# A change to a kernel

A Trainium2 kernel in raw Bass. Each change is traced through the code before it is run; then its result is given, and at the end why.

## The inputs

From the reference program:

~~~python
D_MODEL = 1024
BATCH = 1
SEQ = 256
DEPTH = 2
HEAD_DIM = 64
H_SB = 4
H_FOX = 4
H_MLA = 4
H_DIL = 4
N_HEADS_OUT = H_SB + H_FOX + H_MLA + H_DIL
D_MIX = N_HEADS_OUT * HEAD_DIM
Q_BLOCK = 128
ROPE_THETA = 10000.0
MLA_Q_LORA = 256
MLA_KV_LORA = 128
MLA_NOPE = 64
MLA_ROPE = 32
MLA_V = HEAD_DIM
DIL_BRANCHES = ((128, 1), (512, 4), (2048, 16))
N_BR = len(DIL_BRANCHES)
N_SB = 3 * H_SB * HEAD_DIM
N_FOX = 3 * H_FOX * HEAD_DIM + H_FOX
N_MLA = MLA_Q_LORA + MLA_KV_LORA + MLA_ROPE
N_DIL = 3 * N_BR * H_DIL * HEAD_DIM
N_IN = N_SB + N_FOX + N_MLA + N_DIL
N_GROUPS = 4
EXPERTS_PER_GROUP = 4
N_EXPERTS = N_GROUPS * EXPERTS_PER_GROUP
TOP_K = 2
D_EXPERT = 512
MOE_BLOCK = 256
LN_EPS = 1e-5
RMS_EPS = 1e-6
D_FF = ((8 * D_MODEL // 3 + 127) // 128) * 128
FFN_HALF = 0.5
N_SUB = 3
ML_HEADS = 4
ML_QK = D_MODEL // 2
ML_V = D_MODEL
ML_DK = ML_QK // ML_HEADS
ML_DV = ML_V // ML_HEADS
ML_CHUNK = 64
ML_IN = 2 * ML_QK + 2 * ML_V + 2 * ML_HEADS
MB_EXPAND = 2
MB_GROUPS = 4
def setup_inputs(seed=0):
    out = dict(first_inputs(seed))
    for name, value in second_inputs(seed + 1).items():
        if name != "x":
            out[name + "_2"] = value
    return out
def setup_inputs(seed=0):
    import zlib
    import numpy as np
    out = dict(_drawn_inputs(seed))
    spreads = {}
    factors = {'b_forget': 3.361,
     'g_cq': 7.152,
     'g_ckv': 5.346,
     'g_head': 4.293,
     'b_group': 8.0,
     'b_expert': 8.0,
     'mb_conv_b_2': 8.0,
     'mb_D_2': 3.714}
    for name, (base, spread) in spreads.items():
        noise = np.random.default_rng([zlib.crc32(name.encode()), seed]).standard_normal(out[name].shape)
        drawn = base * np.exp(spread * noise) if base else spread * noise
        out[name] = __import__('jax').numpy.asarray(drawn.astype(out[name].dtype))
    for name, factor in factors.items():
        out[name] = (out[name] * factor).astype(out[name].dtype)
    return out
~~~

## The kernel

This version passes the check below. Parts that the changes do not touch are left out, as marked.

~~~python
from contextlib import ExitStack, contextmanager
import numpy as np
import concourse.bass as bass
from concourse import mybir
F32 = mybir.dt.float32
F32R = mybir.dt.float32r
ALU = mybir.AluOpType
ACT = mybir.ActivationFunctionType
AX = mybir.AxisListType.X
P = 128
RAW = 3
SPLIT = 2
PIECE = 2048
# ... lines 14 to 18 left out
    def at(self, more=0, times=1, per=1):
        value = times * ((self.count + more) // per)
        for i, n in self.around:
            value = i * (n * times // per) + value
        return value
    def add(self, n=1):
        self.count += n
TALLIES = ("raw", "piece", "proj", "tr_act", "tr_dve", "turn", "row", "y", "mlp", "pe_step",
           "act_step", "dve_step", "head", "group", "gathered", "block", "even", "odd", "fixed", "chunk", "ada", "over", "root")
class Tallies:
    def __init__(self):
        self.raw, self.piece, self.proj = Tally(), Tally(), Tally()
        self.tr_act, self.tr_dve, self.turn, self.row = Tally(), Tally(), Tally(), Tally()
# ... lines 32 to 36 left out
        self.all = (self.raw, self.piece, self.proj, self.tr_act, self.tr_dve, self.turn, self.row,
# ... lines 38 to 42 left out
    def add(self, **more):
        for name, n in more.items():
            self.all[TALLIES.index(name)].add(n)
    @contextmanager
    def loop(self, engine, n, per):
        before = self.counts()
# ... lines 49 to 60 left out
def shape_constants(S):
# ... lines 62 to 82 left out
    return {
# ... lines 84 to 90 left out
        "c_slot": np.broadcast_to(np.arange(512, dtype=np.float32), (P, 512)).copy(),
        "c_row": expert_rows(),
        "c_weight": sublayer_weights(),
        "c_rank": np.broadcast_to(16.0 - np.arange(16, dtype=np.float32), (P, 16)).copy(),
# ... lines 95 to 101 left out
def build(nc, A, out):
    S, D = A["x"].shape[1:]
    L = A["w_in"].shape[0]
    NT = S // P
    KD = D // P
    E, FE = A["w1"].shape[1], A["w1"].shape[3]
    DFF = A["ffn_w1_2"].shape[3]
    HD = 64
    ALPHA = (2.0 * L) ** 0.25
    N_IN = A["w_in"].shape[2]
# ... lines 112 to 114 left out
    MB_DI, MB_G, MB_H = 2048, 4, 32
# ... lines 116 to 118 left out
    with ctx:
        def sb(name, shape):
            return ctx.enter_context(nc.sbuf_tensor(name, shape, F32))
        def sem(name):
            return ctx.enter_context(nc.semaphore(name))
        def at(name, shape, dtype, where):
            return nc.alloc_sbuf_tensor_at(name, shape, dtype, offset=where)
# ... lines 126 to 129 left out
        ring = sb("ring", [P, RAW, PIECE])
        ring_at = nc.sbuf_base - 4 * RAW * PIECE
        w_hi = ctx.enter_context(nc.sbuf_tensor("w_hi", [P, SPLIT, PIECE], F32R))
        w_lo = ctx.enter_context(nc.sbuf_tensor("w_lo", [P, SPLIT, PIECE], F32R))
        assert nc.sbuf_base == ring_at + 4 * (RAW + 2 * SPLIT) * PIECE
        X = sb("X", [P, NT, D])
        Y = sb("Y", [P, NT, D])
        proj_all, proj_at = region("proj", NT * N_IN)
        feat_all, feat_at = region("feat", 28 * S)
        wide, wide_at = region("wide", 4096)
        heads_all, heads_at = region("heads", 6 * 384)
        temp = sb("temp", [P, 3072])
        kv_all, kv_at = region("kv", NT * 512)
        kv = kv_all[:, :].rearrange("p (t n) -> p t n", t=NT)
        proj = proj_all[:, :].rearrange("p (t n) -> p t n", t=NT)
        feat = feat_all[:, :].rearrange("p (b s) -> p b s", s=S)
        heads = heads_all[:, :].rearrange("p (b n) -> p b n", n=384)
        K4 = 4 * KD * S
        XTh = at("XTh", [P, KD, S], F32R, wide_at)
        XTl = at("XTl", [P, KD, S], F32R, wide_at + K4)
# ... lines 150 to 161 left out
        moe_w = at("moe_w", [P, RAW + 2 * SPLIT, PIECE], F32, ring_at)
        fixed_w = [moe_w[:, 2 * k:2 * k + 2, :] for k in range(3)]
        fixed_w.append(proj_all[:, 4096:4096 + 2 * PIECE].rearrange("p (a n) -> p a n", a=2))
        over_w = [moe_w[:, 6, :], temp[:, 0:PIECE], heads_all[:, 0:PIECE]]
# ... lines 166 to 172 left out
        moe_y = temp[:, 2048:3072].rearrange("p (a n) -> p a n", n=512)
# ... lines 174 to 182 left out
        ident = sb("ident", [P, P])
# ... lines 184 to 201 left out
        conv_w = sb("conv_w", [P, 4, 24])
# ... lines 203 to 217 left out
        ps = ctx.enter_context(nc.psum_tensor("ps", [P, 8, 512], F32))
        w_router = temp[:, 0:L * KD * 20].rearrange("p (l k n) -> p l k n", l=L, k=KD)
# ... lines 220 to 229 left out
        piece_done = sem("piece_done")
# ... lines 231 to 233 left out
        proj_act = sem("proj_moved_by_act")
        proj_dve = sem("proj_moved_by_dve")
# ... lines 236 to 251 left out
        stored = sem("stored")
        scores_ready = sem("scores_ready")
        logits_ready = sem("logits_ready")
        probs_ready = sem("probs_ready")
        probs_turned = sem("probs_turned")
        probsT_ready = sem("probsT_ready")
        output_ready = sem("output_ready")
        output_used = sem("output_used")
        ada_added = sem("ada_added")
# ... lines 261 to 266 stand in the diff
        weights_ready = sem("weights_ready")
        state_out = sem("state_out")
        state_used = sem("state_used")
        ones_set = sem("ones_set")
        pick_ready = sem("pick_ready")
        xh_ready = sem("xh_ready")
        xl_ready = sem("xl_ready")
        slots_ready = sem("slots_ready")
        gather_to_act = sem("gathered_for_act")
# ... lines 276 to 325 left out
        def load_piece(sp, t, source):
            slot = t.raw.count % RAW
            blocks, n = source.shape[1:]
            sp.wait_ge(raw_used, t.raw.at(1))
            sp.dma_start(ring[:, slot, 0:blocks * n].rearrange("p (k n) -> p k n", n=n),
                         source).then_inc(raw_ready[slot], 16)
            t.add(raw=1)
        def blocks_of(w):
            return w.rearrange("(k p) n -> p k n", p=P)
        def raw_arrived(eng, t, ahead):
            i = t.raw.count + ahead
            eng.wait_ge(raw_ready[i % RAW], t.raw.at(RAW + ahead, 16, RAW))
        def split_scalar(act, t, n=PIECE, raw_ahead=0):
            raw_arrived(act, t, t.ahead + raw_ahead)
            act.wait_ge(piece_done, t.piece.at(1 + t.ahead))
            i = (t.piece.count + t.ahead) % SPLIT
            j = (t.raw.count + t.ahead + raw_ahead) % RAW
            nc.scalar.copy(w_hi[:, i, 0:n], ring[:, j, 0:n]).then_inc(hi_ready, 1)
            t.ahead += 1
        def split_vector(dve, t, n=PIECE, raw_ahead=0):
            dve.wait_ge(hi_ready, t.piece.at(1 + t.ahead))
            i = (t.piece.count + t.ahead) % SPLIT
            j = (t.raw.count + t.ahead + raw_ahead) % RAW
            nc.vector.tensor_tensor(w_lo[:, i, 0:n], ring[:, j, 0:n], w_hi[:, i, 0:n].bitcast(F32),
                                    ALU.subtract).then_inc(raw_used, 1)
            t.ahead += 1
        def used(t):
            t.add(raw=1, piece=1)
            t.ahead -= 1
        def split_arrived(pe, t, raw_ahead=0):
            pe.wait_ge(raw_used, t.raw.at(RAW + 1 + raw_ahead))
        def parts(t, n):
            i = t.piece.count % SPLIT
            b = PIECE // n
            return tuple(w[:, i, 0:b * n].rearrange("p (k n) -> p k n", n=n) for w in (w_hi, w_lo))
        def product(out, stat, moving, start, stop):
            (sh, sl), (mh, ml) = stat, moving
            nc.tensor.matmul(out, sh, mh, start=start, stop=False)
            nc.tensor.matmul(out, sh, ml, start=False, stop=False)
            return nc.tensor.matmul(out, sl, mh, start=False, stop=stop)
        def products_ready(eng, t, more=1):
            eng.wait_ge(piece_done, t.piece.at(more + SPLIT))
        KH = KD // 2
        x_lhs = lambda b, tt: (XTh[:, b, tt * P:(tt + 1) * P], XTl[:, b, tt * P:(tt + 1) * P])
        def project_sync(sp, t, w, c0, widths):
            for n in widths:
                for k0 in range(0, w.shape[0], KH * P):
# ... lines 373 to 379 stand in the diff
                for k in range(depth):
                    split_arrived(pe, t)
                    wh, wl = parts(t, n)
                    for tt in range(NT):
                        for b in range(KH):
                            last = product(ps[:, 2 * (j % 2) + tt, 0:n], lhs(k * KH + b, tt),
                                           (wh[:, b, :], wl[:, b, :]),
                                           start=(k == 0 and b == 0), stop=(k == depth - 1 and b == KH - 1))
# ... lines 388 to 397 stand in the diff
                    if k < depth - 1:
                        if sizes:
                            split(eng, t, sizes.pop(0))
                        t.add(piece=0)
                    else:
                        if sizes:
                            split(eng, t, sizes.pop(0))
                        eng.wait_ge(piece_done, t.piece.at(1 + SPLIT + k))
                        take(j, ps[:, 2 * (j % 2) + tt, 0:n]).then_inc(proj_act if tt == 0 else proj_dve, 1)
# ... lines 407 to 412 stand in the diff
        def to_proj(eng, tt, c0, widths):
            starts = [c0 + sum(widths[:j]) for j in range(len(widths))]
            def take(j, src):
                dst = proj[:, tt, starts[j]:starts[j] + widths[j]]
                if tt == 0:
                    return nc.scalar.copy(dst, src)
                return nc.vector.tensor_copy(dst, src)
            return take
        def transpose_tensor(pe, t, groups):
            for g, blocks in enumerate(groups):
# ... lines 423 to 427 left out
                for n, c, src in blocks:
                    last = nc.tensor.transpose(ps[0:n, bank, c:c + src.shape[0]], src, ident[:, :])
# ... lines 430 to 435 left out
        def transposed_move_scalar(act, t, groups):
            for g, moves in enumerate(groups):
                if g % 2 == 0:
                    act.wait_ge(tr_to_act, t.tr_act.at(1))
                    for dst, n, c0, c1, scale in moves:
                        if scale is None:
                            last = nc.scalar.copy(dst, ps[0:n, 4, c0:c1])
                        else:
                            last = nc.scalar.activation(dst, ps[0:n, 4, c0:c1], ACT.Copy, scale=scale)
# ... lines 445 to 448 left out
        def transposed_move_vector(dve, t, groups):
            for g, moves in enumerate(groups):
                if g % 2 == 1:
                    dve.wait_ge(tr_to_dve, t.tr_dve.at(1))
                    for dst, n, c0, c1, scale in moves:
                        if scale is None:
                            last = nc.vector.tensor_copy(dst, ps[0:n, 5, c0:c1])
                        else:
                            last = nc.vector.tensor_scalar(dst, ps[0:n, 5, c0:c1], scale, None, ALU.mult)
# ... lines 458 to 461 left out
        def transposed(eng, t):
            eng.wait_ge(tr_act, t.tr_act.at(1))
            eng.wait_ge(tr_dve, t.tr_dve.at(1))
        def pairs(src, dst, blocks, scale=None):
            reads, moves = [], []
            for b in range(0, blocks, 2):
# ... lines 468 to 470 left out
                moves.append([(dst(x), src(x, 0).shape[1], (x - b) * S, (x - b + 1) * S,
                               scale(x) if scale else None) for x in got])
            return reads, moves
        def turn_groups(src, high, low, blocks, scale=None):
            reads, moves = [], []
            for b in range(0, blocks, 2):
                got = [x for x in (b, b + 1) if x < blocks]
                reads.append([((x - b) * S + tt * P, src(x, tt)) for x in got for tt in range(NT)])
                if scale is None:
# ... lines 480 to 482 left out
                else:
                    moves.append([(high[:, x, :], low[:, x, :], (x - b) * S, (x - b + 1) * S, scale(x))
                                  for x in got])
            return reads, moves
        def x_groups(buf):
            return turn_groups(lambda b, tt: buf[:, tt, b * P:(b + 1) * P], XTh, XTl, KD)
        def turn_tensor(pe, t, groups):
            for g, blocks in enumerate(groups):
                pe.wait_ge(turned_lo, t.turn.at(1))
                for c, src in blocks:
                    last = nc.tensor.transpose(ps[:, 4 + g % 2, c:c + P], src, ident[:, :])
                last.then_inc(turned, 1)
                t.add(turn=1)
            pe.wait_ge(turned_lo, t.turn.at(2))
        def turn_scalar(act, t, groups):
            for g, moves in enumerate(groups):
                act.wait_ge(turned, t.turn.at(1))
                for high, low, c0, c1, scale in moves:
                    src = ps[:, 4 + g % 2, c0:c1]
                    if scale is None:
                        last = nc.scalar.copy(high, src)
                    else:
                        last = nc.scalar.activation(high, src, ACT.Copy, scale=scale)
                last.then_inc(turned_hi, 1)
                t.add(turn=1)
        def turn_vector(dve, t, groups):
            for g, moves in enumerate(groups):
                dve.wait_ge(turned_hi, t.turn.at(1))
                for high, low, c0, c1, scale in moves:
                    src = ps[:, 4 + g % 2, c0:c1]
                    if scale is None:
                        last = nc.vector.tensor_tensor(low, src, high.bitcast(F32), ALU.subtract)
                    else:
                        last = nc.vector.scalar_tensor_tensor(low, src, scale, high.bitcast(F32), ALU.mult,
                                                              ALU.subtract)
                last.then_inc(turned_lo, 1)
                t.add(turn=1)
        def row_tensor(pe, t, layer, r, bank):
# ... lines 521 to 523 left out
            for h in range(2):
                last = nc.tensor.matmul(ps[:, bank + h, :],
                                        ident[:, r:r + 1].to_broadcast([P, P]),
# ... lines 527 to 530 left out
        def rsqrt_scalar(act, t, n):
# ... lines 532 to 534 left out
            nc.scalar.activation(rs[:, 2, 0:n], rs[:, 1, 0:n], ACT.Exp, scale=-0.5).then_inc(act_did, 1)
# ... lines 536 to 562 left out
        def softplus_scalar(act, t, n):
            act.wait_ge(dve_did, t.dve_step.at(1))
            nc.scalar.activation(small[:, 1, 0:n], small[:, 3, 0:n], ACT.Exp, scale=-1.0)
# ... lines 566 to 600 left out
        def up_sync(sp, t, w, n):
            if n == 512:
                load_piece(sp, t, blocks_of(w[0:KH * P, :]))
                load_piece(sp, t, blocks_of(w[KH * P:D, :]))
            else:
                load_piece(sp, t, blocks_of(w))
        def mlp_up_tensor(pe, t, n):
            for m in range(2):
                k = n // 256
                for i in range(k):
                    split_arrived(pe, t)
                    wh, wl = parts(t, n)
                    if m == 0 and i == 0:
                        pe.wait_ge(h_ready, t.mlp.at(1))
                    for tt in range(NT):
                        for b in range(KD // k):
                            last = product(ps[:, 2 * m + tt, 0:n], x_lhs(i * (KD // k) + b, tt),
                                           (wh[:, b, :], wl[:, b, :]), start=(i == 0 and b == 0),
                                           stop=(i == k - 1 and b == KD // k - 1))
                    last.then_inc(piece_done, 1)
                    t.add(raw=1, piece=1)
        def mlp_turn_tensor(pe, t, n):
            pe.wait_ge(h_ready, t.mlp.at(2))
            pe.wait_ge(hT_ready, t.mlp.at(1))
            for b in range(n // P):
                for tt in range(NT):
                    c = (b % 2) * S + tt * P
                    last = nc.tensor.transpose(ps[:, 4 + b // 2, c:c + P],
                                               mlp_h[:, tt, b * P:(b + 1) * P], ident[:, :])
            last.then_inc(hT_psum, 1)
            t.add(mlp=1)
        def mlp_down_tensor(pe, t, n):
            pe.wait_ge(hT_ready, t.mlp.at(1))
            for h in range(2):
                split_arrived(pe, t)
                wh, wl = parts(t, 512)
                for tt in range(NT):
                    pe.wait_ge(y_used, t.y.at(0, 2) + (tt + 1))
                    for b in range(n // P):
                        s = slice(tt * P, (tt + 1) * P)
                        last = product(ps[:, 6 + tt, :], (hTh[:, b, s], hTl[:, b, s]),
                                       (wh[:, b, :], wl[:, b, :]), start=(b == 0), stop=(b == n // P - 1))
                    if tt == 0:
                        last.then_inc(y_ready, 1)
                last.then_inc(piece_done, 1)
                t.add(y=1, raw=1, piece=1)
        def silu_scalar(act, t, n):
            act.wait_ge(piece_done, t.piece.at(n // 256 + SPLIT))
            act.wait_ge(h_ready, t.mlp.at(1))
            nc.scalar.activation(mlp_silu[:, :, 0:n], ps[:, 0:2, 0:n], ACT.Silu).then_inc(silu_done, 1)
        def mlp_turn_scalar(act, t, n):
            act.wait_ge(hT_psum, t.mlp.at(1))
            w = n // P
            nc.scalar.copy(hTh[:, 0:w, :].rearrange("p b s -> p (b s)"),
                           ps[:, 4:4 + w // 2, :].rearrange("p b n -> p (b n)")).then_inc(hT_hi, 1)
            t.add(mlp=1)
        def h_vector(dve, t, n):
            dve.wait_ge(silu_done, t.mlp.at(1))
            dve.wait_ge(piece_done, t.piece.at(2 * (n // 256) + SPLIT))
# ... lines 660 to 668 left out
        def y_vector(dve, t, h, weight, piece):
            for tt in range(NT):
                if tt == 0:
                    dve.wait_ge(y_ready, t.y.at(1))
                else:
                    dve.wait_ge(piece_done, t.piece.at(piece + SPLIT))
# ... lines 675 to 681 left out
        ADA_IN_HEADS = 28
        def ada_sync(sp, t, l, first, last):
            w = A["ada_w_2"][l].rearrange("(p k) n -> p k n", k=KD)
            by_row = w.rearrange("p k (i h n) -> p k h i n", h=2, n=512)
            for i in range(first, last):
                g, k = i // KD, i % KD
                if g < 4:
                    load_piece(sp, t, by_row[:, k, g % 2, 4 * (g // 2):4 * (g // 2) + 4, :])
                else:
                    load_piece(sp, t, w[:, 2 * k:2 * k + 2, 8 * D:9 * D])
        def ada_tensor(pe, t, first, last):
            for i in range(first, last):
# ... lines 694 to 697 left out
                piece = ring[:, t.raw.count % RAW, :].rearrange("p (a n) -> p a n", n=512)
                for q in range(4):
# ... lines 700 to 706 left out
                    done_ = nc.tensor.matmul(ps[32 * j:32 * j + 32, 7, :], c_wide[:, feature, at_column:at_column + 32],
                                             piece[:, q, :], start=start, stop=stop)
                done_.then_inc(raw_used, 1)
                t.add(raw=1)
                if k == KD - 1 or i == ADA_PIECES - 1:
                    t.add(ada=1)
        def ada_vector(dve, t, l, g):
            behind = 0 if KD * (g + 1) <= ADA_IN_HEADS else 2
            dve.wait_ge(raw_used, t.raw.at(RAW + min(KD * (g + 1), ADA_PIECES) + behind))
            parts_ = [(slice(0, P), g % 2)] if g < 4 else [(slice(32, 64), 0), (slice(64, 96), 1)]
# ... lines 717 to 721 left out
        def stage_sync(sp, t, w1, w3, w2, n):
            up_sync(sp, t, w1, n)
            up_sync(sp, t, w3, n)
            load_piece(sp, t, blocks_of(w2[:, 0:512]))
            load_piece(sp, t, blocks_of(w2[:, 512:D]))
            t.add(mlp=1, y=2, piece=2 * (n // 256) + 2)
# ... lines 728 to 731 left out
        def stage_scalar(act, t):
            split_scalar(act, t)
            silu_scalar(act, t, 512)
            for _ in range(5):
                split_scalar(act, t)
            for _ in range(6):
                used(t)
            t.add(y=2)
            mlp_turn_scalar(act, t, 512)
        def stage_vector(dve, t, weight):
            mlp_turn_vector(dve, t, 512)
            split_vector(dve, t)
            split_vector(dve, t)
            split_vector(dve, t)
            h_vector(dve, t, 512)
            split_vector(dve, t)
            y_vector(dve, t, 0, weight, 5)
            split_vector(dve, t)
            y_vector(dve, t, 1, weight, 6)
            split_vector(dve, t)
            for _ in range(6):
                used(t)
            t.add(mlp=1)
        STAGE = tuple(dict(raw=6, piece=6, mlp=1, y=2).get(n, 0) for n in TALLIES)
        def mlp_sync(sp, t, n, rest, w1, w3, w2, w1r, w3r, w2r):
            up_sync(sp, t, w1(0), 512)
            up_sync(sp, t, w3(0), 512)
            t.add(mlp=1, piece=4)
# ... lines 760 to 762 left out
            load_piece(sp, t, blocks_of(w2r[:, 0:512]))
            load_piece(sp, t, blocks_of(w2r[:, 512:D]))
            t.add(y=2, piece=2)
# ... lines 766 to 775 left out
        def mlp_scalar(act, t, n, rest):
            split_scalar(act, t)
# ... lines 778 to 828 left out
        def expert_sync(sp, t, l):
            sp.wait_ge(raw_used, t.raw.at(RAW))
            sp.dma_start(kv_all[:, 0:512], A["c_slot"]).then_inc(slots_ready, 16)
            sp.wait_ge(piece_done, t.piece.at(SPLIT))
# ... lines 833 to 859 left out
        def mod_pool(pool, o, c):
# ... lines 861 to 875 left out
            elif o == 2:
                pool.dma_start(mod_bias[here], mod_part(A["ada_b_2"], l, s)).then_inc(mod_in, 16)
# ... lines 878 to 933 left out
        def expert_tensor(pe, t):
# ... lines 935 to 965 left out
            def turn(f):
                pe.wait_ge(moe_h_done, t.fixed.at(f + 1))
                for q in range(2):
                    last = nc.tensor.transpose(ps[:, 4, (f % 2) * 256 + q * P:(f % 2) * 256 + (q + 1) * P],
                                               moe_h[:, f % 2, :].rearrange("p (c q) -> p q c", q=2)[:, q, :],
                                               ident[:, :])
                last.then_inc(moe_turned, 1)
# ... lines 973 to 1047 left out
        def expert_scalar(act, t):
            for _ in GROUPS:
                n = 64 * N_OVER if _ == 2 else 512
                for i in range(4):
                    act.wait_ge(gather_to_act, t.gathered.at(i + 1))
                    nc.scalar.copy(XG[_][:, 2 * i, 0:n], ps[:, 2, 0:n]).then_inc(gather_act, 1)
                t.add(group=1, gathered=4)
            def silu(f):
                act.wait_ge(up_done, t.fixed.at(f + 1))
                if f >= 2:
                    act.wait_ge(moe_h_done, t.fixed.at(f - 1))
                nc.scalar.activation(moe_silu[:, f % 2, :], ps[:, f % 2, 0:256], ACT.Silu).then_inc(moe_silu_done, 1)
            def store(f):
# ... lines 1061 to 1063 left out
                nc.scalar.copy(moe_y[:, f % 2, :], ps[:, 6 + f % 2, :]).then_inc(y_moved, 1)
# ... lines 1065 to 1068 left out
            def over_silu_(o):
# ... lines 1070 to 1072 left out
                nc.scalar.activation(over_silu[:, :], ps[:, 2, 0:256], ACT.Silu).then_inc(over_silu_done, 1)
            def over_store(o):
# ... lines 1075 to 1077 left out
                nc.scalar.copy(over_y, ps[:, 5, :]).then_inc(over_y_moved, 1)
# ... lines 1079 to 1094 left out
        def expert_vector(dve, t, l, first, second):
# ... lines 1096 to 1107 left out
            def move(g):
                n = 64 * N_OVER if GROUPS[g] == 2 else 512
                for i in range(4):
                    dve.wait_ge(gather_to_dve, t.gathered.at(4 * g + i + 1))
                    nc.vector.tensor_copy(XG[GROUPS[g]][:, 2 * i + 1, 0:n], ps[:, 3, 0:n]).then_inc(gather_dve, 1)
# ... lines 1113 to 1191 left out
        def attention_prepare_tensor(pe, t):
# ... lines 1193 to 1197 left out
            pe.wait_ge(raw_used, t.raw.at(RAW + 2))
# ... lines 1199 to 1210 left out
            for j, (b0, nb, n) in enumerate(((0, 2, 384), (2, 1, 512))):
                wh, wl = parts(t, n)
# ... lines 1213 to 1217 left out
                last.then_inc(piece_done, 1)
# ... lines 1219 to 1225 left out
        def attention_prepare_scalar(act, t, l):
# ... lines 1227 to 1244 left out
            for dst, n in ((q_mla[:, 0, :], 384), (kv[:, 0, :], 512)):
                products_ready(act, t)
                nc.scalar.copy(dst, ps[:, 0 if n == 384 else 2, 0:n]).then_inc(proj_act, 1)
# ... lines 1248 to 1269 left out
        def attention_prepare_vector(dve, t, l):
# ... lines 1271 to 1310 left out
            for dst, n in ((q_mla[:, 1, :], 384), (kv[:, 1, :], 512)):
                products_ready(dve, t)
                nc.vector.tensor_copy(dst, ps[:, 1 if n == 384 else 3, 0:n]).then_inc(proj_dve, 1)
# ... lines 1314 to 1412 left out
        def softmax_heads_tensor(pe, t):
# ... lines 1414 to 1435 left out
            def turn(i):
                pe.wait_ge(probs_ready, t.head.at(i + 1))
                if i >= 2:
                    pe.wait_ge(probsT_ready, t.head.at(i - 1))
                for c in range(3):
                    last = nc.tensor.transpose(ps[:, 2 + i % 2, c * P:(c + 1) * P],
                                               probs(i)[:, c * P:(c + 1) * P], ident[:, :])
                last.then_inc(probs_turned, 1)
# ... lines 1444 to 1459 left out
        def softmax_heads_scalar(act, t):
# ... lines 1461 to 1468 left out
            def move(i):
                act.wait_ge(probs_turned, t.head.at(i + 1))
                if i >= 2:
                    act.wait_ge(output_ready, t.head.at(i - 1))
                nc.scalar.copy(probsT(i), ps[:, 2 + i % 2, 0:384]).then_inc(probsT_ready, 1)
# ... lines 1474 to 1484 left out
                nc.vector.scalar_tensor_tensor(logits(i), ps[:, scores_bank(i), 0:384], HEADS[i]["scale"],
                                               masks[:, HEADS[i]["mask"], :], ALU.mult, ALU.add)
# ... lines 1487 to 1514 left out
        def attention_finish_tensor(pe, t, l):
            pe.wait_ge(raw_used, t.raw.at(RAW + 2))
# ... lines 1517 to 1523 left out
        def attention_finish_scalar(act, t, l):
# ... lines 1525 to 1533 left out
            nc.scalar.activation(temp[:, 0:2048], wide[:, 0:2048], ACT.Square).then_inc(act_did, 1)
# ... lines 1535 to 1538 left out
            def take(j, src):
                return nc.scalar.copy(Y[:, 0, j * 512:(j + 1) * 512], src)
            project_move(act, t, split_scalar, 0, OUT, take)
        def attention_finish_vector(dve, t, l):
            m, total = lse[:, 3, :], lse[:, 4, :]
            t.add(raw=ADA_IN_HEADS)
            dve.wait_ge(raw_used, t.raw.at(RAW))
# ... lines 1546 to 1592 left out
            def take(j, src):
                s = slice(j * 512, (j + 1) * 512)
                return nc.vector.scalar_tensor_tensor(Y[:, 1, s], X[:, 1, s], ALPHA, src, ALU.mult, ALU.add)
# ... lines 1596 to 1619 left out
        def route_scalar(act, t):
            turn_scalar(act, t, x_groups(X)[1])
            nc.scalar.copy(Xh[:, :, :, :], X[:, :, :].rearrange("p t (f j) -> p t j f", j=KD)).then_inc(xh_ready, 1)
# ... lines 1623 to 1762 left out
        def first_layer_sync(sp, t, l):
            sp.wait_ge(down_done, t.fixed.at(1))
            attention_sync(sp, t, l)
            t.add(piece=24)
# ... lines 1767 to 1797 left out
        carried = temp[:, 0:NT * D].rearrange("p (t d) -> p t d", t=NT)
        def squares_scalar(act, buf, tt, at):
            nc.scalar.activation(temp[:, 2 * D:3 * D], buf[:, tt, :], ACT.Square, accum_out=small[:, 7, at:at + 1])
# ... lines 1801 to 1831 left out
        def before_tensor(pe, t, n):
            projected(pe, t)
            for g in range(4):
                tt, b0 = g // 2, 4 * (g % 2)
                pe.wait_ge(y_new, 2 * n + tt + 1)
                for i in range(4):
                    last = nc.tensor.transpose(ps[:, 4 + g, i * P:(i + 1) * P],
                                               Y[:, tt, (b0 + i) * P:(b0 + i + 1) * P], ident[:, :])
                last.then_inc(turned, 1)
                t.add(turn=1)
            pe.wait_ge(turned_lo, t.turn.at(2))
        def before_scalar(act, t, n):
# ... lines 1844 to 1849 left out
            if n == 0:
                split_scalar(act, t)
            split_scalar(act, t)
            for g in range(4):
                tt, b0 = g // 2, 4 * (g % 2)
                act.wait_ge(turned, t.turn.at(1))
                nc.scalar.copy(XTh[:, b0:b0 + 4, tt * P:(tt + 1) * P],
                               ps[:, 4 + g, :].rearrange("p (b s) -> p b s", s=P)).then_inc(turned_hi, 1)
                t.add(turn=1)
        def before_vector(dve, t, n, clear):
# ... lines 1860 to 1867 left out
            split_vector(dve, t)
            for g in range(4):
                tt, b0 = g // 2, 4 * (g % 2)
                at = (slice(None), slice(b0, b0 + 4), slice(tt * P, (tt + 1) * P))
                dve.wait_ge(turned_hi, t.turn.at(1))
                TT(XTl[at], ps[:, 4 + g, :].rearrange("p (b s) -> p b s", s=P), XTh[at].bitcast(F32),
                   ALU.subtract).then_inc(turned_lo, 1)
                t.add(turn=1)
            split_vector(dve, t)
# ... lines 1877 to 1879 left out
        def after_scalar(act, t, n, ffn):
            for tt in range(NT):
# ... lines 1882 to 1885 left out
                else:
                    act.wait_ge(proj_dve, t.proj.at(1))
                squares_scalar(act, Y, tt, tt)
            if n + 1 < len(SECOND):
                split_scalar(act, t)
# ... lines 1891 to 1901 left out
        def ffn_sync(sp, t, l, f):
            w1, w3, w2 = A["ffn_w1_2"][l, f], A["ffn_w3_2"][l, f], A["ffn_w2_2"][l, f]
# ... lines 1904 to 1914 left out
        def to_buffer(buf, tt, widths):
            starts = [sum(widths[:j]) for j in range(len(widths))]
            def take(j, src):
                dst = buf[:, tt, starts[j]:starts[j] + widths[j]]
                return nc.scalar.copy(dst, src) if tt == 0 else nc.vector.tensor_copy(dst, src)
            return take
        def qk_blocks():
            src = lambda b, tt: mlp_proj[:, tt, b * P:(b + 1) * P]
            reads, _ = pairs(src, lambda b: feat[:, b, :], 8)
            return reads, [[(feat[:, b:b + 2, :].rearrange("p b s -> p (b s)"), P, 0, 2 * S, None)]
# ... lines 1925 to 1928 left out
        def mlstm_sync(sp, t):
            project_sync(sp, t, A["ml_w_in_2"][0], 0, ML_W)
            project_sync(sp, t, A["ml_w_out_2"][0], 0, OUT)
        def mlstm_tensor(pe, t):
            project_tensor(pe, t, x_lhs, ML_W)
            projected(pe, t)
# ... lines 1935 to 1943 left out
            for tt in range(NT):
                last = nc.tensor.transpose(ps[0:4, 1, tt * P:(tt + 1) * P], a_tok[:, 4 * tt:4 * tt + 4], ident[:, :])
# ... lines 1946 to 1948 left out
            for h in range(ML_HEADS):
                q, k = feat[:, h, :], feat[:, 4 + h, :]
                pick = ident[0:4, h:h + 1].to_broadcast([4, P])
# ... lines 1952 to 1957 left out
                for c in range(3):
                    last = nc.tensor.transpose(ps[:, 2, c * P:(c + 1) * P], heads[:, 2, c * P:(c + 1) * P],
                                               ident[:, :])
# ... lines 1961 to 1970 left out
            project_tensor(pe, t, o_lhs, OUT)
        def mlstm_scalar(act, t):
            project_move(act, t, split_scalar, 0, ML_W, to_buffer(mlp_proj, 0, ML_W))
            project_first(act, t, split_scalar, OUT)
# ... lines 1975 to 1977 left out
            for h in range(ML_HEADS):
# ... lines 1979 to 1985 left out
                nc.scalar.copy(heads[:, 4, :], ps[:, 2, 0:384]).then_inc(act_did, 1)
                t.add(pe_step=3, act_step=2, dve_step=3)
            projected(act, t)
# ... lines 1989 to 1991 left out
            nc.scalar.activation(temp[:, 0:2 * D], wide[:, 0:2 * D], ACT.Square)
# ... lines 1993 to 1996 left out
            project_move(act, t, split_scalar, 0, OUT, lambda j, src: nc.scalar.copy(Y[:, 0, j * 512:(j + 1) * 512], src))
        def mlstm_vector(dve, t):
            project_move(dve, t, split_vector, 1, ML_W, to_buffer(mlp_proj, 1, ML_W))
            project_first(dve, t, split_vector, OUT)
            projected(dve, t)
# ... lines 2002 to 2053 left out
            nc.vector.tensor_reduce(small[:, 7, 0:8], temp[:, 0:2 * D].rearrange("p (n d) -> p n d", d=ML_DV),
# ... lines 2055 to 2057 left out
                                    ALU.add).then_inc(mean_ready, 1)
            root_arrived(dve, t)
            w3 = wide[:, 0:2 * D].rearrange("p (n d) -> p n d", d=ML_DV)
            TT(w3, w3, rs[:, 2, 0:8].unsqueeze(2).to_broadcast([P, 8, ML_DV]), ALU.mult)
            dve.drain().then_inc(dve_did, 1)
            t.add(act_step=1, dve_step=2)
            TT(ml_out, ml_out, mlp_proj[:, :, 2 * ML_QK + ML_V:ML_GATE], ALU.mult)
            dve.drain().then_inc(dve_did, 1)
            turn_vector(dve, t, ml_blocks()[1])
# ... lines 2067 to 2077 stand in the diff
        def xs_blocks():
            reads, moves = [], []
            for tt in range(NT):
                for b in range(0, 16, 4):
                    reads.append([(P, i * P, feat[:, b + i, tt * P:(tt + 1) * P]) for i in range(4)])
                    moves.append([(xs[:, tt, b * P:(b + 4) * P], P, 0, 512, None)])
            return reads, moves
        def mb_blocks():
# ... lines 2086 to 2114 stand in the diff
            projected(pe, t)
            for g in range(MB_G):
                Bg, Cg = feat[:, 16 + g, :], feat[:, 20 + g, :]
                nc.tensor.matmul(ps[:, g, 0:S], Bg[:, 0:P], Cg, start=True, stop=True)
                last = nc.tensor.matmul(ps[:, g, S:384], Bg[:, P:S], Cg[:, P:S], start=True, stop=True)
            last.then_inc(pe_did, 1)
            pe.wait_ge(dve_did, t.dve_step.at(3))
            pe.wait_ge(mid_loaded, 16)
            dA = tok32(dtA)
# ... lines 2124 to 2133 left out
            def row(h):
                if h >= 4:
                    pe.wait_ge(decay_ready, h - 3)
                nc.tensor.matmul(ps[:, h % 4, 0:S], ident[0:32, h:h + 1].to_broadcast([32, P]),
# ... lines 2138 to 2144 left out
            for h in range(3):
                row(h)
            for h in range(MB_H):
                if h + 3 < MB_H:
                    row(h + 3)
                output(h)
            t.add(act_step=2, dve_step=3, root=1)
            pe.wait_ge(dve_did, t.dve_step.at())
# ... lines 2153 to 2172 stand in the diff
            act.drain()
            nc.scalar.activation(A_log, A_log, ACT.Exp).then_inc(act_did, 1)
            t.add(pe_step=2, act_step=1, dve_step=3)
            for h in range(MB_H):
                act.wait_ge(decay_ready, h + 1)
                if h >= 2:
                    act.wait_ge(weights_ready, h - 1)
                nc.scalar.activation(heads[:, 2 + h % 2, :], heads[:, h % 2, :], ACT.Exp).then_inc(decays, 1)
            act.wait_ge(dve_did, t.dve_step.at(1))
            for i in range(NT):
                for g in range(4):
                    last = nc.scalar.activation(temp[:, 0:512], xs[:, i, g * 512:(g + 1) * 512], ACT.Square,
                                                accum_out=small[:, 7, 4 * i + g:4 * i + g + 1])
                    act.drain()
            act.drain().then_inc(act_did, 1)
            t.add(act_step=2, dve_step=3, root=1)
            act.drain().then_inc(act_did, 1)
            turn_scalar(act, t, mb_blocks()[1])
            project_move(act, t, split_scalar, 0, OUT,
# ... lines 2192 to 2217 stand in the diff
            TT(tok32(small[:, 0, :]), tok32(dt_tok), dt_bias.unsqueeze(1).to_broadcast([P, NT, 32]), ALU.add)
            dve.drain()
            softplus_vector(dve, t, 64)
            t.add(act_step=1)
            dve.wait_ge(act_did, t.act_step.at())
            nc.vector.tensor_copy(dt_tok, small[:, 5, :])
            STT(tok32(dtA), tok32(small[:, 5, :]), -1.0, A_log.unsqueeze(1).to_broadcast([P, NT, 32]),
                ALU.mult, ALU.mult).then_inc(dve_did, 1)
# ... lines 2226 to 2233 left out
            am, dts = tok32(a_mid), tok32(dt_tok)
# ... lines 2235 to 2242 left out
            def weights(h):
# ... lines 2244 to 2246 left out
                for st, (c0, c1) in enumerate(((0, S), (S, 384))):
                    last = STT(heads[:, 4 + h % 2, c0:c1], heads[:, 2 + h % 2, c0:c1], dts[:, st, h:h + 1],
                               bc[:, h // (MB_H // MB_G), c0:c1], ALU.mult, ALU.mult)
# ... lines 2250 to 2264 left out
            TT(xs, xs, mb_z, ALU.mult)
# ... lines 2266 to 2277 left out
            project_move(dve, t, split_vector, 1, OUT,
                         lambda j, src: nc.vector.tensor_copy(Y[:, 1, j * 512:(j + 1) * 512], src), depth=4)
            projected(dve, t)
        def loads():
            a = A
# ... lines 2283 to 2300 left out
            for j in range(4):
                out.append((conv_w[:, j, :], a["mb_conv_w_2"][0, j].rearrange("(b p) -> p b", p=P)))
# ... lines 2303 to 2331 left out
        def _(pool):
# ... lines 2333 to 2349 left out
            pool.dma_start(mid[:, :, :], A["c_mid"]).then_inc(mid_loaded, 16)
            sublayers_pool(pool)
        @block.tensor
        def _(pe):
            t = Tallies()
            pe.sem_inc(piece_done, SPLIT)
# ... lines 2356 to 2371 left out
        def _(act):
            t = Tallies()
            act.dma_start(X[:, :, :], A["x"][0].rearrange("(t p) d -> p t d", p=P)).then_inc(x_loaded, 16)
            act.dma_start(ident[:, :], A["c_ident"]).then_inc(ident_loaded, 16)
            act.dma_start(c_feat[:, :], A["c_2"][0].rearrange("(p j) -> p j", j=KD)).then_inc(c_loaded, 16)
            for s in (proj_act, tr_act):
# ... lines 2378 to 2381 left out
            nc.scalar.activation(c_wide[:, :, 31], c_feat[:, :], ACT.Silu)
# ... lines 2383 to 2397 left out
        def _(dve):
            t = Tallies()
            for s, n in ((proj_dve, 1), (tr_dve, 1), (row_used, 1), (ada_added, 1), (h_ready, 1), (hT_ready, 1),
# ... lines 2401 to 2419 left out
def kernel(**inputs):
# ... lines 2421 to 2425 left out
    A = {name: nc.dram_tensor(f"in_{name}", a.shape, F32, kind="ExternalInput").ap()
         for name, a in arrays.items()}
    out = nc.dram_tensor("out", inputs["x"].shape, F32, kind="ExternalOutput").ap()
    build(nc, A, out)
    result = run_bass_kernel_spmd(nc, [{f"in_{name}": a for name, a in arrays.items()}], core_ids=[0])
    return result.results[0]["out"]
~~~

## The check

Each version is built for the chip and then run in the instruction-level simulator with its race detector on. The run must end, and the outputs must be finite and agree with the reference within bounds. A version can fail by a data race, a semaphore race, a deadlock, NaN or inf, wrong values, a read of memory that it has not written, or a refusal by the build. The simulator fills memory that was never written with NaN and refuses most reads of bytes that still belong to an earlier tile.

## Change 1, to the kernel above

~~~diff
--- before.py
+++ after.py
@@ -261,6 +261,8 @@
         mid_loaded = sem("mid_loaded")
         conv_read = sem("conv_read")
         conv_done = sem("conv_done")
+        conv_turned = sem("conv_turned")
+        conv_first = sem("conv_first")
         decay_row = sem("decay_row")
         decay_ready = sem("decay_ready")
         decays = sem("decays")
@@ -373,7 +375,7 @@
                     load_piece(sp, t, blocks_of(w[k0:k0 + KH * P, c0:c0 + n]))
                 c0 += n
                 t.add(proj=1)
-        def project_tensor(pe, t, lhs, widths, depth=2):
+        def project_tensor(pe, t, lhs, widths, depth=2, behind=None):
             for j, n in enumerate(widths):
                 pe.wait_ge(proj_act, t.proj.at(1 if j == 0 else 0))
                 pe.wait_ge(proj_dve, t.proj.at(1 if j == 0 else 0))
@@ -388,10 +390,12 @@
                     last.then_inc(piece_done, 1)
                     t.add(raw=1, piece=1)
                 t.add(proj=1)
+                if behind:
+                    behind(j)
         def project_first(eng, t, split, widths):
             for _ in range(2):
                 split(eng, t, KH * widths[0])
-        def project_move(eng, t, split, tt, widths, take, depth=2):
+        def project_move(eng, t, split, tt, widths, take, depth=2, behind=None):
             sizes = [KH * n for n in widths for _ in range(depth)][t.ahead:]
             for j, n in enumerate(widths):
                 for k in range(depth):
@@ -407,6 +411,8 @@
                 for k in range(depth):
                     used(t)
                 t.add(proj=1)
+                if behind:
+                    behind(j)
         def projected(eng, t):
             eng.wait_ge(proj_act, t.proj.at(1))
             eng.wait_ge(proj_dve, t.proj.at(1))
@@ -2067,11 +2073,13 @@
             project_move(dve, t, split_vector, 1, OUT, lambda j, src: nc.vector.tensor_copy(Y[:, 1, j * 512:(j + 1) * 512], src))
             projected(dve, t)
         MB_CB = 24
-        Z_W = [512] * 4
+        XBC = 6
+        Z_W = [512] * 4 + [512] * XBC + [32]
         mb_z = flat[:, 0:NT * MB_DI].rearrange("p (t n) -> p t n", t=NT)
         xs = wide[:, :].rearrange("p (t n) -> p t n", t=NT)
         bc = temp[:, 0:4 * 384].rearrange("p (g n) -> p g n", n=384)
-        conv_acc = temp[:, 1536:3072].rearrange("p (a n) -> p a n", n=S)
+        conv_acc = temp[:, 0:2048].rearrange("p (a n) -> p a n", n=S)
+        xbc = heads_all[:, 0:2048].rearrange("p (a t n) -> p a t n", a=2, t=NT)
         dt_tok, dtA, a_mid = (small[:, 8 + i, :] for i in range(3))
         dt_bias, A_log, D_skip = (mb_head[:, i, :] for i in range(3))
         tok32 = lambda a: a.rearrange("p (t h) -> p t h", t=NT)
@@ -2086,29 +2094,25 @@
             return turn_groups(lambda b, tt: xs[:, tt, b * P:(b + 1) * P], MTh, MTl, 16,
                                lambda b: mb_norm[:, b:b + 1])
         def mamba_sync(sp, t):
-            w = A["mb_w_in_2"][0]
-            project_sync(sp, t, w, 0, Z_W)
-            for j in range(MB_CB // 2):
-                load_piece(sp, t, blocks_of(w[:, MB_DI + j * 256:MB_DI + (j + 1) * 256]))
-            project_sync(sp, t, w, 2 * MB_DI + 2 * MB_G * P, [32])
+            project_sync(sp, t, A["mb_w_in_2"][0], 0, Z_W)
             project_sync(sp, t, A["mb_w_out_2"][0], 0, OUT)
+        def xbc_source(c, i):
+            return ps[:, 4 + 2 * (c % 2) + i // 2, (i % 2) * S:(i % 2 + 1) * S]
         def mamba_tensor(pe, t):
-            project_tensor(pe, t, x_lhs, Z_W)
-            projected(pe, t)
-            for j in range(MB_CB // 2):
-                if j >= 4:
-                    pe.wait_ge(conv_read, 2 * (j - 3))
-                split_arrived(pe, t)
-                wh, wl = parts(t, 256)
-                for i in range(2):
-                    s = slice(i * P, (i + 1) * P)
-                    for b in range(KD):
-                        last = product(ps[:, j % 4, i * S:(i + 1) * S], (wh[:, b, s], wl[:, b, s]),
-                                       (XTh[:, b, :], XTl[:, b, :]), start=(b == 0), stop=(b == KD - 1))
-                last.then_inc(piece_done, 1)
-                t.add(raw=1, piece=1)
-            pe.wait_ge(conv_read, MB_CB)
-            project_tensor(pe, t, x_lhs, [32])
+            def turn(j):
+                c = j - 5
+                if c < 0:
+                    return
+                pe.wait_ge(proj_act, t.proj.at())
+                pe.wait_ge(proj_dve, t.proj.at())
+                if c >= 2:
+                    pe.wait_ge(conv_read, 4 * (c - 1))
+                for i in range(4):
+                    for tt in range(NT):
+                        last = nc.tensor.transpose(xbc_source(c, i)[:, tt * P:(tt + 1) * P],
+                                                   xbc[:, c % 2, tt, i * P:(i + 1) * P], ident[:, :])
+                last.then_inc(conv_turned, 1)
+            project_tensor(pe, t, x_lhs, Z_W, behind=turn)
             pe.wait_ge(conv_done, MB_CB)
             transpose_tensor(pe, t, xs_blocks()[0])
             transposed(pe, t)
@@ -2153,20 +2157,39 @@
             turn_tensor(pe, t, mb_blocks()[0])
             m_lhs = lambda b, tt: (MTh[:, b, tt * P:(tt + 1) * P], MTl[:, b, tt * P:(tt + 1) * P])
             project_tensor(pe, t, m_lhs, OUT, depth=4)
+        def mamba_take(eng, tt):
+            move = nc.scalar.copy if tt == 0 else nc.vector.tensor_copy
+            def take(j, src):
+                c = j - 4
+                if c < 0:
+                    return move(mb_z[:, tt, j * 512:(j + 1) * 512], src)
+                if c == XBC:
+                    return move(tok32(dt_tok)[:, tt, :], src)
+                if c >= 2:
+                    eng.wait_ge(conv_turned, c - 1)
+                return move(xbc[:, c % 2, tt, :], src)
+            return take
         def mamba_scalar(act, t):
-            project_move(act, t, split_scalar, 0, Z_W, to_buffer(mb_z, 0, Z_W))
-            split_scalar(act, t)
-            split_scalar(act, t)
-            for j in range(MB_CB // 2):
-                split_scalar(act, t, PIECE if j < MB_CB // 2 - 2 else KH * 32)
-                for b in (2 * j, 2 * j + 1):
+            def silu(c):
+                for b in range(4 * c, 4 * c + 4):
                     act.wait_ge(conv_read, b + 1)
-                    nc.scalar.activation(feat[:, b, :], conv_acc[:, b % 6, :], ACT.Silu,
+                    nc.scalar.activation(feat[:, b, :], conv_acc[:, b % 8, :], ACT.Silu,
                                          bias=conv_b[:, b:b + 1]).then_inc(conv_done, 1)
-                used(t)
+            def first_tap(j):
+                c = j - 5
+                if c < 0:
+                    return
+                act.wait_ge(conv_turned, c + 1)
+                for i in range(4):
+                    b = 4 * c + i
+                    nc.scalar.activation(conv_acc[:, b % 8, :], xbc_source(c, i), ACT.Copy,
+                                         scale=conv_w[:, 3, b:b + 1]).then_inc(conv_first, 1)
+                if c > 0:
+                    silu(c - 1)
+            project_move(act, t, split_scalar, 0, Z_W, mamba_take(act, 0), behind=first_tap)
+            silu(XBC - 1)
             projected(act, t)
             nc.scalar.activation(mb_z, mb_z, ACT.Silu)
-            project_move(act, t, split_scalar, 0, [32], lambda j, src: nc.scalar.copy(tok32(dt_tok)[:, 0, :], src))
             project_first(act, t, split_scalar, OUT)
             transposed_move_scalar(act, t, xs_blocks()[1])
             softplus_scalar(act, t, 64)
@@ -2192,26 +2215,22 @@
                          lambda j, src: nc.scalar.copy(Y[:, 0, j * 512:(j + 1) * 512], src), depth=4)
         def mamba_vector(dve, t):
             TT, STT = nc.vector.tensor_tensor, nc.vector.scalar_tensor_tensor
-            project_move(dve, t, split_vector, 1, Z_W, to_buffer(mb_z, 1, Z_W))
-            split_vector(dve, t)
-            split_vector(dve, t)
-            for j in range(MB_CB // 2):
-                split_vector(dve, t, PIECE if j < MB_CB // 2 - 2 else KH * 32)
-                products_ready(dve, t)
-                for i in range(2):
-                    b = 2 * j + i
-                    src = ps[:, j % 4, i * S:(i + 1) * S]
-                    acc = conv_acc[:, b % 6, :]
-                    if b >= 6:
-                        dve.wait_ge(conv_done, b - 5)
-                    nc.vector.tensor_scalar(acc, src, conv_w[:, 3, b:b + 1], None, ALU.mult)
+            def conv(j):
+                c = j - 5
+                if c < 0:
+                    return
+                dve.wait_ge(conv_turned, c + 1)
+                for i in range(4):
+                    b = 4 * c + i
+                    src, acc = xbc_source(c, i), conv_acc[:, b % 8, :]
+                    dve.wait_ge(conv_first, b + 1)
                     for d in (1, 2, 3):
-                        dve.drain()
+                        if d > 1:
+                            dve.drain()
                         last = STT(acc[:, d:S], src[:, 0:S - d], conv_w[:, 3 - d, b:b + 1], acc[:, d:S],
                                    ALU.mult, ALU.add)
                     last.then_inc(conv_read, 1)
-                used(t)
-            project_move(dve, t, split_vector, 1, [32], lambda j, src: nc.vector.tensor_copy(tok32(dt_tok)[:, 1, :], src))
+            project_move(dve, t, split_vector, 1, Z_W, mamba_take(dve, 1), behind=conv)
             projected(dve, t)
             project_first(dve, t, split_vector, OUT)
             transposed_move_vector(dve, t, xs_blocks()[1])
~~~

### Trace

1. Hunks in order.
 - Two new semaphores: `conv_turned`, `conv_first`.
 - `project_tensor` and `project_move` gain `behind(j)`, called after `t.add(proj=1)`.
 - `Z_W` grows to 4 z chunks, 6 xBC chunks of 512 and one of 32. `conv_acc` moves to `temp[:, 0:2048]` (8 slots of 256). New `xbc` takes `heads_all[:, 0:2048]`.
 - `mamba_sync` becomes one `project_sync`.
 - PE: `turn(j)` transposes xBC into banks 4 to 7 and raises `conv_turned`.
 - ACT: `mamba_take`, `first_tap`, `silu`.
 - DVE: `conv` with taps 1 to 3.

2. Weight columns. The chunks end at 2048, 5120 and 5152. The old 32-wide piece began at `2 * MB_DI + 2 * MB_G * P` = 4096 + 1024 = 5120. A 512 chunk has four blocks, so b = 4c+i covers 0 to 23. The last split size is KH*32 = 128 columns for each of two pieces, the same shape that the old `[32]` projection used. The indices agree.

3. Is the moved chunk present when PE transposes it? `turn(j)` runs with the tally at j+1 and waits `proj_act` and `proj_dve` at that count. DVE's startup list shows `(proj_dve, 1)`, and ACT's loop names `proj_act`; with one initial increment, j+1 means moves 0 to j-1 are complete. Chunk c = j-5 was move j-1. At j=5, move 4 wrote slot 0; at j=7, move 6 wrote slot 0 again as chunk 2; at j=10, move 9 wrote chunk 5 in slot 1. Both token halves are awaited.

4. Can move c overwrite `xbc` before it is read? `eng.wait_ge(conv_turned, c - 1)` for c=2 asks for 1, which is chunk 0's transposes; for c=5 it asks for 4, which is chunk 3. Each is the previous occupant of the slot. That increment comes from `turn(j-1)`, ahead of projection j on PE, so the wait can be met.

5. Do PE's writes to banks 4 to 7 meet old readers? Chunk c waits `conv_read` at 4(c-1), so chunk c-2's DVE taps are finished. Each DVE block waited `conv_first` b+1, so ACT's read is finished too. Projections use `2 * (j % 2) + tt`, banks 0 to 3, which are disjoint. Later `xs_blocks` transposes in banks 4 and 5 follow `conv_done` 24. PE against the readers is ordered.

6. Cycle check at j=7, c=2. PE needs moves through 6 and `conv_read` 4. DVE's `conv(5)` supplies the 4 after `conv_turned` 1 and `conv_first` 1 to 4, which ACT's `first_tap(5)` issues. ACT then runs `first_tap(6)`, whose `silu(0)` needs `conv_read` 4. Last trip: `first_tap(10)` issues taps 20 to 23 and then `silu(4)`; `silu(5)` follows the move loop. Splits for j+1 are issued inside move j, before `behind`. No cycle appears.

7. Accumulator slots. Chunk c uses half c%2 of the eight. ACT rewrites the half of chunk c-2 after its own `silu(c-2)`, which was issued in the preceding callback; the ScalarE queue is strict FIFO. Those silus waited on `conv_read`, so DVE has left the slots. The first tap fills all 256 columns, so no unwritten column reaches the silu. DVE's d=1 waits on ACT's completion increment, and d=2 and d=3 follow drains. Skipping the drain at d=1 is sound, since the preceding DVE instruction wrote another slot.

8. Overlap of `bc` (`temp[:, 0:1536]`) with the accumulators. PE passes `conv_done` 24 before its B/C products, and `bc`'s values must derive from those products. The line that fills `bc` is left out, so its own wait cannot be read; a wait on `pe_did` would imply all silus complete. For `heads_all`, the later decay use also follows these PE steps by the printed waits. Earlier users of `heads_all` are left out.

9. Operands. ACT Copy with a per-partition scale is already used by `turn_scalar` with `mb_norm[:, b:b + 1]`. PSUM sources on ACT and DVE are legal, with one PSUM tensor in each STT. ACT is a new reader of `conv_w`, filled by `loads()`; the wait for those loads is left out. ACT already read `conv_b`, whose load is not printed.

10. Do ACT and DVE meet in one bank? `xbc_source` puts i=0 and i=1 in bank 4 + 2*(c%2), and i=2 and i=3 in the next. ACT increments `conv_first` after every block. For c=0, ACT's tap for i=0 reads bank 4, columns 0 to 255, then gives 1. DVE passes `dve.wait_ge(conv_first, 1)` and reads the same columns three times with `STT`. ACT meanwhile goes straight on to i=1, which reads bank 4, columns 256 to 511, with no wait between the two activations. Both cover all 128 partitions.

11. What orders those two reads? `conv_turned` was passed by both. `conv_first` 1 precedes DVE's start but says nothing of ACT's next block. ACT's next wait on `conv_read` stands in `silu(c - 1)`, after all four taps. Nothing separates ACT's i=1 from DVE's i=0. The Trainium skill's PSUM page says that two engines on the same bank and quadrant at once raise `PSUM_COLLISION`, ScalarE read with VectorE read included and disjoint columns included. The same happens at i=3 against i=2, and for each of the six chunks, on banks 6 and 7 too.

12. Would the old code have met this? There only DVE read the convolution banks, and PE came back to one after `conv_read`. The printed `turn_vector` waits for `turned_hi` before rereading ACT's bank, and the next group uses the other bank. The new per-block handoff drops that separation within a bank.

13. Values otherwise agree: tap 3 on the current token, taps 2, 1, 0 on shifts 1, 2, 3, bias in the silu. `dt_tok` is written by both engines and `projected` precedes its use.

14. Weighing. The byte-level waits close everywhere that the printed lines allow. The remaining fault is step 11: unordered reads of one PSUM bank by ACT and DVE, repeated in every chunk. Both bytes are only read, so a detector that looks solely at overlapping bytes would let it through, which keeps a pass quite possible. The forecast is a bank conflict first met at chunk 0, bank 4.

Verdict before the run: it fails with a data race (chance of passing: 46 in 100).

### Result

The version failed with a data race.

~~~text
PsumBankConflict: PSUM bank conflict (core 0): DVE READ(ps) and the earlier Activation READ(ps) both use PSUM bank 4, partitions 0-31, and nothing orders them: the earlier instruction is Activation instruction #747 and engine DVE is only synchronized with Activation instructions through #746.
Prior Instruction I-9989 : ACT Activation out=[dt.float32@temp_set+256:[[3072, 128], [1, 256]]] in=[dt.float32@ps_set+2304:[[4096, 128], [1, 256]], 0, dt.float32@conv_w_set+73:[[96, 128], [1, 1]], 0] func=ActivationFunctionType.Copy  update:S[conv_first]++1
Current Instruction I-12288 : DVE TensorScalarPtr wait:S[conv_first]>=1 out=[dt.float32@temp_set+1:[[3072, 128], [1, 255]]] in=[dt.float32@ps_set+2048:[[4096, 128], [1, 255]], dt.float32@conv_w_set+48:[[96, 128], [1, 1]], dt.float32@temp_set+1:[[3072, 128], [1, 255]]] op0=AluOpType.mult reverse0=False op1=AluOpType.add reverse1=False apply_transpose=False is_tensor_scalar_addr=False is_scalar_tensor_tensor=True is_tensor_tensor_scan=False negate_second_output=False 
~~~

## Trying a fix

Steps 10 and 11 found this fault: Activation #747 at `ps_set+2304` is block i=1 in bank 4, while DVE's d=1 tap at `ps_set+2048`, released by `conv_first` 1, is ordered only through #746. DVE must await both ACT reads of each bank.

~~~diff
--- before.py
+++ after.py
@@ -2224,5 +2224,5 @@
                     b = 4 * c + i
                     src, acc = xbc_source(c, i), conv_acc[:, b % 8, :]
-                    dve.wait_ge(conv_first, b + 1)
+                    dve.wait_ge(conv_first, b + 2 - i % 2)
                     for d in (1, 2, 3):
                         if d > 1:
~~~

The waits become 4c+2 for i=0 and 1, and 4c+4 for i=2 and 3, so DVE enters a bank only after both ACT taps have left it. ACT issues its four taps without waiting for DVE, so no cycle arises, and 24 remains the last count. Bank reuse is covered by `conv_read` and `conv_turned`. The risk left is a conflict over `temp` or `heads_all` in left-out lines that the first error hid. Chance of passing: 84 in 100.

The patched version failed with a data race.

~~~text
RaceCondition: Single-core race (core 0)
WRITE(temp) without proper synchronization with prior op READ(temp) which is Activation instruction #757, but this WRITE is only synchronized with Activation instructions through #752.
Prior Instruction I-10007 : ACT Activation wait:S[conv_read]>=1 out=[dt.float32@feat_set:[[7168, 128], [1, 256]]] in=[dt.float32@temp_set:[[3072, 128], [1, 256]], dt.float32@conv_b_set:[[24, 128], [1, 1]], 1, 0] func=ActivationFunctionType.Silu  update:S[conv_done]++1
Current Instruction I-10024 : ACT Activation wait:S[conv_turned]>=3 out=[dt.float32@temp_set:[[3072, 128], [1, 256]]] in=[dt.float32@ps_set+2048:[[4096, 128], [1, 256]], 0, dt.float32@conv_w_set+80:[[96, 128], [1, 1]], 0] func=ActivationFunctionType.Copy  update:S[conv_first]++1
~~~

### A second try, on top of the first

The first fault is gone: no bank conflict is reported now, and another fault that it hid shows. Activation #757, the silu of b=0, reads `temp` columns 0 to 255. The current Activation, `first_tap(7)` with c=2, i=0, b=8, rewrites slot 8 % 8 = 0, and is synchronized only through #752. Its `conv_turned` 3 implies earlier ACT moves, not the completion of `silu(0)`, issued in `first_tap(6)`. Step 7 took queue order for completion. The change gave the first write of a reused slot to ACT, where DVE had waited `conv_done`, b - 5 for six slots. With eight slots block b must follow silu b-8, hence `conv_done` b-7. One wait per chunk, 4(c-1), covers all four blocks from c=2 on. ACT is the place, since DVE's taps follow it through `conv_first`.

~~~diff
--- before.py
+++ after.py
@@ -2181,4 +2181,6 @@
                     return
                 act.wait_ge(conv_turned, c + 1)
+                if c >= 2:
+                    act.wait_ge(conv_done, 4 * (c - 1))
                 for i in range(4):
                     b = 4 * c + i
~~~

At chunk c ACT has already issued `silu(c - 2)`, which brings `conv_done` to exactly 4(c-1), so the wait can be met and later increments come after it. Its `conv_read` needs were awaited in the preceding callback, so no cycle arises. The `xbc` slots are ordered by `conv_turned`, and `dt_tok` and `mb_z` by `projected`. The risk left is a third hazard, most likely where `temp` or `heads_all` is reused in left-out lines. Chance of passing: 84 in 100.

The patched version passed the check.

The run confirms that both hazards are ordered for the checker; the patched version was not run on a chip. The patch cures the fault: it gives up only the overlap of DVE's first block in a bank with ACT's second, and ACT's next taps now await its own silus. At odd i the count b + 1 is already met. The first try put the remaining risk "in left-out lines"; the second fault lay in the printed `first_tap` and `silu`.

## Why change 1 failed

Two rules decide the case. The Trainium skill's PSUM page says that ScalarE and VectorE reads of one bank and quadrant collide even at disjoint columns, with `PSUM_COLLISION` and wrong data. Before the change only DVE read the convolution's products in PSUM. A chip is exposed whenever the reads overlap (not run).

The second is the checker's, shown by the first try: a rewrite of an accumulator needs the completion of its last reader, on the same engine too. Issue order on ACT did not count. Before the change DVE made the first write and waited for `conv_done`. Whether a chip would misorder that pair was not run.

The trace in hindsight. The forecast of the bank conflict was right, and steps 10 and 11 decided it. A second fault stood behind it. Step 7 closed ACT's accumulator reuse on strict FIFO issue, and the run of the first try shows that the checker does not accept this, so step 14's "The byte-level waits close everywhere that the printed lines allow" is false. The patched version adds a `conv_done` wait there and passes.

Three side statements are false without changing a finding. Step 1 says "`mamba_sync` becomes one `project_sync`"; the diff leaves two calls, one for `mb_w_in_2` and one for `mb_w_out_2`. Step 10 says DVE "reads the same columns three times"; `src[:, 0:S - d]` gives columns 0 to 254, 253 and 252. Step 7 says "the preceding DVE instruction wrote another slot"; at i=0 in `conv` it is the move made by `mamba_take`, into `xbc` or `dt_tok`.

Step 14's doubt about a detector that sees only bytes is settled: it tracks banks, reads against reads included. Steps 8 and 9 rested partly on left-out lines.

To carry over. When a change lets ScalarE and VectorE both read PSUM with a semaphore counted per block, compute each block's bank and check that the count covers every block the first engine will still touch in that bank before it is refilled. Two reads by different engines at disjoint columns of one bank and quadrant still need an order. When the first write of a reused buffer moves to another engine, keep that write ordered after the completion of its last reader; the checker asks this even if that reader runs on the same engine.
